# A change to a kernel

A Trainium2 kernel in Tile. Each change is traced through the code before it is run; then its result is given, and at the end why.

## The inputs

From the reference program:

~~~python
D_MODEL = 1024
BATCH = 1
SEQ = 512
DEPTH = 2
HEAD_DIM = 64
ROPE_THETA = 10000.0
BLOCK = 128
NORM_EPS = 1e-6
NEG_INF = -1e30
DA_HEADS = D_MODEL // (2 * HEAD_DIM)
DA_QK = DA_HEADS * 2 * HEAD_DIM
DA_V = DA_HEADS * 2 * HEAD_DIM
WINDOW = 128
SW_HEADS = D_MODEL // HEAD_DIM
SW_KV_HEADS = 4
SW_GROUP = SW_HEADS // SW_KV_HEADS
FFN_HIDDEN = ((8 * D_MODEL // 3 + 255) // 256) * 256
N_A = DEPTH // 2
N_B = DEPTH - N_A
kernel_name = 'yoco_diffattn_swa_sink_hybrid'
_drawn_inputs = setup_inputs
def setup_inputs(seed: int = 0) -> dict:
    key = jax.random.key(seed)
    ks = jax.random.split(key, 24)
    f32 = jnp.float32
    def w(k, shape, fan_in):
        return jax.random.normal(k, shape, f32) * (fan_in ** -0.5)
    def gain(k, shape):
        return 1.0 + 0.02 * jax.random.normal(k, shape, f32)
    x = jax.random.normal(ks[0], (BATCH, SEQ, D_MODEL), f32)
    offset = jax.random.randint(ks[1], (BATCH, 1), 0, 4096, dtype=jnp.int32)
    positions = jnp.arange(SEQ, dtype=jnp.int32)[None, :] + offset
    return {
        'x': x,
        'positions': positions,
        'attn_norm': gain(ks[2], (DEPTH, D_MODEL)),
        'ffn_norm': gain(ks[3], (DEPTH, D_MODEL)),
        'w_gate_up': w(ks[4], (DEPTH, D_MODEL, 2 * FFN_HIDDEN), D_MODEL),
        'w_down': w(ks[5], (DEPTH, FFN_HIDDEN, D_MODEL), FFN_HIDDEN),
        'da_w_qkv': w(ks[6], (N_A, D_MODEL, 2 * DA_QK + DA_V), D_MODEL),
        'da_q_norm': gain(ks[7], (N_A, 2, HEAD_DIM)),
        'da_k_norm': gain(ks[8], (N_A, 2, HEAD_DIM)),
        'da_lambda': 0.1 * jax.random.normal(ks[9], (N_A, 4, HEAD_DIM), f32),
        'da_subln': gain(ks[10], (N_A, 2 * HEAD_DIM)),
        'da_w_o': w(ks[11], (N_A, DA_V, D_MODEL), DA_V),
        'kv_norm': gain(ks[12], (D_MODEL,)),
        'w_kv': w(ks[13], (D_MODEL, 2 * SW_KV_HEADS * HEAD_DIM), D_MODEL),
        'k_norm': gain(ks[14], (HEAD_DIM,)),
        'sw_w_q': w(ks[15], (N_B, D_MODEL, SW_HEADS * HEAD_DIM), D_MODEL),
        'sw_q_norm': gain(ks[16], (N_B, HEAD_DIM)),
        'sw_sinks': 0.5 * jax.random.normal(ks[17], (N_B, SW_HEADS), f32),
        'sw_w_o': w(ks[18], (N_B, SW_HEADS * HEAD_DIM, D_MODEL), SW_HEADS * HEAD_DIM),
    }
def setup_inputs(seed=0):
    import zlib
    import numpy as np
    out = dict(_drawn_inputs(seed))
    spreads = {}
    factors = {'ffn_norm': 3.415,
     'da_q_norm': 3.642,
     'da_k_norm': 3.502,
     'da_lambda': 3.51,
     'da_subln': 3.241,
     'kv_norm': 8.0,
     'k_norm': 8.0,
     'sw_q_norm': 8.0,
     'sw_sinks': 56.484}
    for name, (base, spread) in spreads.items():
        noise = np.random.default_rng([zlib.crc32(name.encode()), seed]).standard_normal(out[name].shape)
        drawn = base * np.exp(spread * noise) if base else spread * noise
        out[name] = __import__('jax').numpy.asarray(drawn.astype(out[name].dtype))
    for name, factor in factors.items():
        out[name] = (out[name] * factor).astype(out[name].dtype)
    return out
~~~

## The kernel

This version passes the check below.

~~~python
import math
from contextlib import ExitStack
import concourse.bass as bass
import concourse.tile as tile
from concourse import mybir
from concourse.masks import make_identity
from concourse._compat import with_exitstack
F32 = mybir.dt.float32
F32R = mybir.dt.float32r
I32 = mybir.dt.int32
AF = mybir.ActivationFunctionType
ALU = mybir.AluOpType
AX = mybir.AxisListType
PSUM = bass.MemoryType.PSUM
P = 128
S = 512
NT = S // P
D = 1024
KT = D // P
HD = 64
FFN = 2816
NQ = FFN // 256
EPS = 1e-6
NEG = -1e30
SCALE = 0.125
LAM0 = 0.8 - 0.6 * math.exp(-0.3 * 0)
BOOST = 400
RAWB = 3
HLB = 4
def two_pi_parts():
    rest, parts = 2.0 * math.pi, []
    for _ in range(5):
        e = math.floor(math.log2(rest))
        step = 2.0 ** (e - 7)
        part = math.floor(rest / step) * step
        parts.append(part)
        rest -= part
    parts.append(rest)
    return parts
@with_exitstack
def tile_yoco_hybrid(
    ctx: ExitStack,
    tc: tile.TileContext,
    x_in: bass.AP,
    positions: bass.AP,
    attn_norm: bass.AP,
    ffn_norm: bass.AP,
    w_gate_up: bass.AP,
    w_down: bass.AP,
    da_w_qkv: bass.AP,
    da_q_norm: bass.AP,
    da_k_norm: bass.AP,
    da_lambda: bass.AP,
    da_subln: bass.AP,
    da_w_o: bass.AP,
    kv_norm: bass.AP,
    w_kv: bass.AP,
    k_norm: bass.AP,
    sw_w_q: bass.AP,
    sw_q_norm: bass.AP,
    sw_sinks: bass.AP,
    sw_w_o: bass.AP,
    inv_freq: bass.AP,
    out: bass.AP,
):
    nc = tc.nc
    count = [0]
    def nm(s):
        count[0] += 1
        return f"{s}_{count[0]}"
    cp = ctx.enter_context(tc.tile_pool(name="cp", bufs=1))
    xp = ctx.enter_context(tc.tile_pool(name="xp", bufs=1))
    wp = ctx.enter_context(tc.tile_pool(name="wp", bufs=1))
    sp = ctx.enter_context(tc.tile_pool(name="sp", bufs=1))
    ps = ctx.enter_context(tc.tile_pool(name="ps", bufs=1, space=PSUM))
    def acc(tag="acc"):
        return ps.tile([P, 512], F32, name=nm("acc"), tag=tag, bufs=4)
    def att():
        return ps.tile([P, 512], F32, name=nm("att"), tag="att", bufs=4)
    def small(shape, tag, bufs=4, dt=F32):
        return sp.tile(shape, dt, name=nm(tag), tag=tag, bufs=bufs)
    xs = xp.tile([P, NT, D], F32, name="xs")
    xv = x_in[0].rearrange("(t p) d -> p t d", p=P)
    for t in range(NT):
        eng = nc.sync if t % 2 == 0 else nc.scalar
        eng.dma_start(out=xs[:, t, :], in_=xv[:, t, :])
    grow = wp.tile([25, P], F32, name="grow", tag="raw", bufs=RAWB)
    nc.gpsimd.dma_start(out=grow[0:16, :], in_=attn_norm.rearrange("l (k p) -> (l k) p", p=P))
    nc.gpsimd.dma_start(out=grow[16:24, :], in_=kv_norm.rearrange("(k p) -> k p", p=P))
    nc.gpsimd.dma_start(out=grow[24:25, :], in_=da_subln)
    ident = cp.tile([P, P], F32, name="ident")
    make_identity(nc, ident)
    gps = att()
    nc.tensor.transpose(gps[:, 0:25], grow, ident[0:25, 0:25])
    gT = cp.tile([P, 25], F32, name="gT")
    nc.vector.tensor_copy(gT, gps[:, 0:25])
    gsub = cp.tile([P, 1], F32, name="gsub")
    nc.vector.tensor_scalar(gsub, gT[:, 24:25], 1.0 - LAM0, None, op0=ALU.mult)
    def rsq(dst, v, shape, eng=None):
        eng = eng or nc.vector
        n = shape[1]
        y = small([P, 32], "rsq_y", bufs=2)[:, 0:n]
        w = small([P, 32], "rsq_w", bufs=2)[:, 0:n]
        eng.tensor_scalar(w.bitcast(I32), v.bitcast(I32), 1, None, op0=ALU.logical_shift_right)
        eng.tensor_scalar(y.bitcast(I32), w.bitcast(I32), -1.0, float(0x5F3759DF), op0=ALU.mult, op1=ALU.add)
        for it in range(3):
            eng.tensor_tensor(w, y, y, op=ALU.mult)
            eng.scalar_tensor_tensor(w, w, -0.5, v, op0=ALU.mult, op1=ALU.mult)
            eng.scalar_tensor_tensor(dst if it == 2 else y, w, 1.5, y, op0=ALU.add, op1=ALU.mult)
    def load_w(src, a, b, gains=None, lo_eng=None):
        lo_eng = lo_eng or nc.vector
        with tc.high_priority(offset=BOOST):
            raw = wp.tile([P, a, b], F32, name=nm("raw"), tag="raw", bufs=RAWB)
            nc.sync.dma_start(out=raw, in_=src)
            hi = wp.tile([P, a, b], F32R, name=nm("hi"), tag="hi", bufs=HLB)
            lo = wp.tile([P, a, b], F32R, name=nm("lo"), tag="lo", bufs=HLB)
            if gains is None:
                nc.scalar.copy(hi, raw)
                lo_eng.tensor_tensor(lo, raw, hi.bitcast(F32), op=ALU.subtract)
            else:
                for i in range(a):
                    nc.scalar.activation(hi[:, i, :], raw[:, i, :], AF.Copy, scale=gains[i])
                    lo_eng.scalar_tensor_tensor(
                        lo[:, i, :], raw[:, i, :], gains[i], hi[:, i, :].bitcast(F32),
                        op0=ALU.mult, op1=ALU.subtract,
                    )
        return hi, lo
    def mm3(dst, sh, sl, mh, ml, start, stop):
        nc.tensor.matmul(dst, sh, mh, start=start, stop=False)
        nc.tensor.matmul(dst, sh, ml, start=False, stop=False)
        nc.tensor.matmul(dst, sl, mh, start=False, stop=stop)
    def split_evac(hi, lo, src):
        nc.scalar.copy(hi, src)
        nc.vector.tensor_tensor(lo, src, hi.bitcast(F32), op=ALU.subtract)
    def new_hT():
        hh = xp.tile([P, KT, S], F32R, name=nm("hTh"), tag="hTh", bufs=1)
        hl = xp.tile([P, KT, S], F32R, name=nm("hTl"), tag="hTl", bufs=1)
        return hh, hl
    def transpose_in(hT, src, t, halves=(0, 1)):
        for h in halves:
            pt = att()
            for j in range(4):
                k = 4 * h + j
                nc.tensor.transpose(pt[:, j * P:(j + 1) * P], src[:, k * P:(k + 1) * P], ident)
            sl = (slice(None), slice(4 * h, 4 * h + 4), slice(t * P, (t + 1) * P))
            split_evac(hT[0][sl], hT[1][sl], pt.rearrange("p (j q) -> p j q", q=P))
    def gemm_tok(units, hT, width, kts, per_unit, tag="acc"):
        pts = [acc(tag) for _ in range(NT)]
        for k in range(kts):
            hi, lo = units[k // per_unit]
            for t in range(NT):
                tk = slice(t * P, (t + 1) * P)
                mm3(pts[t][:, 0:width], hT[0][:, k, tk], hT[1][:, k, tk],
                    hi[:, k % per_unit, :], lo[:, k % per_unit, :], k == 0, k == kts - 1)
        return pts
    junk = sp.tile([P, D], F32, name="junk")
    def sumsq(dst, src):
        nc.scalar.activation(junk, src, AF.Square, accum_out=dst)
    hT = new_hT()
    ssx = cp.tile([P, NT], F32, name="ssx")
    rx = cp.tile([P, NT], F32, name="rx")
    rx2 = cp.tile([P, NT], F32, name="rx2")
    def row_stats():
        for t in range(NT):
            sumsq(ssx[:, t:t + 1], xs[:, t, :])
        nc.vector.tensor_scalar(ssx, ssx, 1.0 / D, EPS, op0=ALU.mult, op1=ALU.add)
        rsq(rx, ssx, [P, NT])
        nc.vector.scalar_tensor_tensor(rx2, rx, 1.0 / HD, rx, op0=ALU.mult, op1=ALU.mult)
    for t in range(NT):
        transpose_in(hT, xs[:, t, :], t)
    row_stats()
    ones = cp.tile([P, 2], F32, name="ones")
    nc.gpsimd.memset(ones, 1.0)
    maskD = cp.tile([P, 512], F32, name="maskD")
    nc.gpsimd.memset(maskD, 0.0)
    nc.gpsimd.affine_select(out=maskD[:, 384:512], in_=maskD[:, 384:512], pattern=[[-1, P]],
                            compare_op=ALU.is_ge, fill=NEG, base=0, channel_multiplier=1)
    maskS = cp.tile([P, 256], F32, name="maskS")
    nc.gpsimd.memset(maskS, 0.0)
    nc.gpsimd.affine_select(out=maskS[:, 0:P], in_=maskS[:, 0:P], pattern=[[1, P]],
                            compare_op=ALU.is_gt, fill=NEG, base=0, channel_multiplier=-1)
    nc.gpsimd.affine_select(out=maskS[:, P:256], in_=maskS[:, P:256], pattern=[[-1, P]],
                            compare_op=ALU.is_ge, fill=NEG, base=0, channel_multiplier=1)
    cosd = cp.tile([P, NT, 32], F32, name="cosd")
    sind = cp.tile([P, NT, 32], F32, name="sind")
    Cd = cp.tile([P, NT, 2, P], F32, name="Cd")
    Sd = cp.tile([P, NT, 2, P], F32, name="Sd")
    gsw = cp.tile([P, 2, HD], F32, name="gsw")
    nlam = cp.tile([P, 1], F32, name="nlam")
    sinkb = cp.tile([P, 16], F32, name="sinkb")
    nc.gpsimd.dma_start(out=sinkb, in_=sw_sinks[0].partition_broadcast(P))
    with tc.tile_pool(name="init", bufs=1) as ip:
        posi = ip.tile([P, NT], I32, name="posi")
        nc.gpsimd.dma_start(out=posi, in_=positions.rearrange("o (t p) -> p (o t)", p=P))
        invb = ip.tile([P, 32], F32, name="invb")
        nc.gpsimd.dma_start(out=invb, in_=inv_freq[0].partition_broadcast(P))
        gda = ip.tile([P, 2, P], F32, name="gda")
        nc.gpsimd.dma_start(out=gda[:, 0, :], in_=da_q_norm[0].rearrange("c e -> (c e)").partition_broadcast(P))
        nc.gpsimd.dma_start(out=gda[:, 1, :], in_=da_k_norm[0].rearrange("c e -> (c e)").partition_broadcast(P))
        nc.gpsimd.dma_start(out=gsw[:, 0, :], in_=sw_q_norm[0].partition_broadcast(P))
        nc.gpsimd.dma_start(out=gsw[:, 1, :], in_=k_norm.partition_broadcast(P))
        lamb = ip.tile([P, 4, HD], F32, name="lamb")
        nc.gpsimd.dma_start(out=lamb.rearrange("p a b -> p (a b)"),
                            in_=da_lambda[0].rearrange("a b -> (a b)").partition_broadcast(P))
        posf = ip.tile([P, NT], F32, name="posf")
        nc.vector.tensor_copy(posf, posi)
        ang = ip.tile([P, NT, 32], F32, name="ang")
        nc.vector.tensor_tensor(ang, posf.unsqueeze(2).to_broadcast([P, NT, 32]),
                                invb.unsqueeze(1).to_broadcast([P, NT, 32]), op=ALU.mult)
        magic = 1.5 * 2.0 ** 23
        turns = ip.tile([P, NT, 32], F32, name="turns")
        nc.vector.tensor_scalar(turns, ang, 1.0 / (2.0 * math.pi), magic, op0=ALU.mult, op1=ALU.add)
        nc.vector.tensor_scalar(turns, turns, -magic, None, op0=ALU.add)
        for part in two_pi_parts():
            nc.vector.scalar_tensor_tensor(ang, turns, -part, ang, op0=ALU.mult, op1=ALU.add)
        lim = 3.1415925
        nc.vector.tensor_scalar(ang, ang, lim, -lim, op0=ALU.min, op1=ALU.max)
        nc.scalar.activation(sind, ang, AF.Sin)
        nc.vector.scalar_tensor_tensor(turns, ang, -1.0, ang, op0=ALU.mult, op1=ALU.min)
        nc.vector.tensor_scalar(turns, turns, math.pi / 2, None, op0=ALU.add)
        nc.scalar.activation(cosd, turns, AF.Sin)
        for j in range(2):
            for c in range(4):
                gv = gda[:, j, c * 32:(c + 1) * 32].unsqueeze(1).to_broadcast([P, NT, 32])
                nc.gpsimd.tensor_tensor(Cd[:, :, j, c * 32:(c + 1) * 32], cosd, gv, op=ALU.mult)
                nc.gpsimd.tensor_tensor(Sd[:, :, j, c * 32:(c + 1) * 32], sind, gv, op=ALU.mult)
                if c % 2 == 1:
                    sl = Sd[:, :, j, c * 32:(c + 1) * 32]
                    nc.gpsimd.tensor_scalar(sl, sl, -1.0, None, op0=ALU.mult)
        lprod = ip.tile([P, 2, HD], F32, name="lprod")
        nc.vector.tensor_tensor(lprod, lamb[:, 0::2, :], lamb[:, 1::2, :], op=ALU.mult)
        lsum = ip.tile([P, 2], F32, name="lsum")
        nc.vector.tensor_reduce(out=lsum, in_=lprod, axis=AX.X, op=ALU.add)
        nc.scalar.activation(lsum, lsum, AF.Exp)
        nc.vector.tensor_tensor(nlam, lsum[:, 1:2], lsum[:, 0:1], op=ALU.subtract)
        nc.vector.tensor_scalar(nlam, nlam, -LAM0, None, op0=ALU.add)
    def head_stats(ap, ts, groups):
        n = NT * groups
        ss = small([P, 32], "hss", bufs=2)[:, 0:n].rearrange("p (t g) -> p t g", g=groups)
        for t in range(NT):
            sq = ap.tile([P, 512], F32, name=nm("sq"), tag="u", bufs=3)[:, 0:groups * HD]
            nc.scalar.activation(sq, ts[t], AF.Square)
            nc.vector.tensor_reduce(out=ss[:, t, :], in_=sq.rearrange("p (g e) -> p g e", e=HD), axis=AX.X, op=ALU.add)
        nc.vector.tensor_tensor(ss, ss, rx2.unsqueeze(2).to_broadcast([P, NT, groups]), op=ALU.mult)
        flat = ss.rearrange("p t g -> p (t g)")
        nc.vector.tensor_scalar(flat, flat, EPS, None, op0=ALU.add)
        scl = small([P, 32], "hscl", bufs=2)[:, 0:n]
        rsq(scl, flat, [P, n])
        scl3 = scl.rearrange("p (t g) -> p t g", g=groups)
        nc.vector.tensor_tensor(scl3, scl3, rx.unsqueeze(2).to_broadcast([P, NT, groups]), op=ALU.mult)
        return scl3
    def rope(ap, t, scl, groups, C, Sn, view):
        t3 = t.rearrange("p (g e) -> p g e", e=HD)
        nc.vector.tensor_tensor(t3, t3, scl.unsqueeze(2).to_broadcast([P, groups, HD]), op=ALU.mult)
        u = ap.tile([P, 512], F32, name=nm("u"), tag="u", bufs=3)[:, 0:groups * HD]
        nc.gpsimd.tensor_tensor(view(u), view(t), Sn, op=ALU.mult)
        nc.vector.tensor_tensor(view(t), view(t), C, op=ALU.mult)
        u3 = u.rearrange("p (g e) -> p g e", e=HD)
        tds = []
        for g in range(0, groups, 4):
            td = ap.tile([P, 4, 2, HD], F32, name=nm("td"), tag="td", bufs=3)
            gs = slice(g, g + 4)
            nc.vector.tensor_tensor(td[:, :, 0, 0:32], t3[:, gs, 0:32], u3[:, gs, 32:64], op=ALU.add)
            nc.vector.tensor_tensor(td[:, :, 0, 32:64], t3[:, gs, 32:64], u3[:, gs, 0:32], op=ALU.add)
            nc.scalar.copy(td[:, :, 1, :], td[:, :, 0, :])
            tds.append(td)
        return tds
    def dup_transpose(td, g0):
        pt = att()
        for g in range(4):
            nc.tensor.transpose(pt[:, g * P:(g + 1) * P], td[g0 // 4][:, g].rearrange("p a e -> p (a e)"), ident)
        return pt
    def q_evac(ap, pt):
        qh = ap.tile([P, 512], F32R, name=nm("qh"), tag="qh", bufs=2)
        ql = ap.tile([P, 512], F32R, name=nm("ql"), tag="ql", bufs=2)
        split_evac(qh, ql, pt)
        return qh, ql
    def k_evac(kT, t, pt):
        src = pt.rearrange("p (g q) -> p g q", q=P)
        dst = kT[:, :, t * P:(t + 1) * P]
        nc.scalar.copy(dst, src)
        nc.vector.tensor_tensor(dst[HD:P], src[HD:P], dst[HD:P].bitcast(F32), op=ALU.subtract)
    wq3 = da_w_qkv[0].rearrange("(k p) (s n) -> p k s n", p=P, s=3)
    def da_attention(ap, pair, qk_pts, v_gemm):
        ts = []
        for t in range(NT):
            tt = ap.tile([P, 512], F32, name=nm("t"), tag="t", bufs=4)
            nc.scalar.copy(tt, qk_pts[t])
            ts.append(tt)
        scl = head_stats(ap, ts, 8)
        v_pts = v_gemm()
        vs = []
        for t in range(NT):
            vh = ap.tile([P, 256], F32R, name=nm("vh"), tag="vh", bufs=5)
            vl = ap.tile([P, 256], F32R, name=nm("vl"), tag="vl", bufs=5)
            nc.scalar.activation(vh, v_pts[t][:, 0:256], AF.Copy, scale=rx[:, t:t + 1])
            nc.vector.scalar_tensor_tensor(vl, v_pts[t][:, 0:256], rx[:, t:t + 1], vh.bitcast(F32),
                                           op0=ALU.mult, op1=ALU.subtract)
            vs.append((vh, vl))
        kT = ap.tile([P, 4, S], F32R, name=nm("kT"), tag="kT", bufs=1)
        outs = []
        for hf in range(2):
            aT = []
            for h in range(2):
                aT.append([[ap.tile([P, 2, 256], F32R, name=nm("aT"), tag=f"aT{e}", bufs=4) for _ in range(1 + hf)] for e in range(2)])
            for i in (2 * hf, 2 * hf + 1):
                n = (i + 1) * P
                def view(z):
                    return z.rearrange("p (j h e) -> p j h e", j=2, h=2)
                C = Cd[:, i].unsqueeze(2).to_broadcast([P, 2, 2, P])
                Sn = Sd[:, i].unsqueeze(2).to_broadcast([P, 2, 2, P])
                td = rope(ap, ts[i], scl[:, i, :], 8, C, Sn, view)
                k_evac(kT, i, dup_transpose(td, 4))
                qh, ql = q_evac(ap, dup_transpose(td, 0))
                mx = small([P, 4], "mx")
                sm = small([P, 4], "sm")
                sb = []
                for h in range(2):
                    sh = ap.tile([P, 2, 512], F32, name=nm("s"), tag="s", bufs=3)
                    for c in range(2):
                        g = 2 * h + c
                        pt = att()
                        gq = slice(g * P, (g + 1) * P)
                        nc.tensor.matmul(pt[:, 0:n], qh[:, gq], kT[:, g, 0:n], start=True, stop=False)
                        nc.tensor.matmul(pt[:, 0:n], ql[:, gq], kT[:, g, 0:n], start=False, stop=True)
                        nc.vector.tensor_tensor_reduce(
                            out=sh[:, c, 0:n], in0=pt[:, 0:n], in1=maskD[:, 512 - n:512], scale=1.0, scalar=-3e38,
                            op0=ALU.add, op1=ALU.max, accum_out=mx[:, g:g + 1])
                    sb.append(sh)
                nc.vector.tensor_scalar(mx, mx, -SCALE, None, op0=ALU.mult)
                for h in range(2):
                    for c in range(2):
                        g = 2 * h + c
                        nc.scalar.activation(sb[h][:, c, 0:n], sb[h][:, c, 0:n], AF.Exp, bias=mx[:, g:g + 1],
                                             scale=SCALE, accum_out=sm[:, g:g + 1])
                rs = small([P, 4], "rs")
                nc.vector.reciprocal(rs, sm)
                cl = small([P, 2], "cl")
                nc.vector.tensor_scalar(cl, rs[:, 1::2], nlam, None, op0=ALU.mult)
                for h in range(2):
                    p0, p1 = sb[h][:, 0, 0:n], sb[h][:, 1, 0:n]
                    nc.vector.tensor_scalar(p0, p0, rs[:, 2 * h:2 * h + 1], None, op0=ALU.mult)
                    nc.vector.scalar_tensor_tensor(p0, p1, cl[:, h:h + 1], p0, op0=ALU.mult, op1=ALU.add)
                    pt = att()
                    for j in range(i + 1):
                        nc.tensor.transpose(pt[:, j * P:(j + 1) * P], p0[:, j * P:(j + 1) * P], ident)
                    for jp in range(0, i + 1, 2):
                        w = min(2, i + 1 - jp)
                        sl = (slice(None), slice(0, w), slice((i % 2) * P, (i % 2) * P + P))
                        split_evac(aT[h][0][jp // 2][sl], aT[h][1][jp // 2][sl],
                                   pt[:, jp * P:(jp + w) * P].rearrange("p (j q) -> p j q", q=P))
            po = att()
            for h in range(2):
                nj = 2 + 2 * hf
                for j in range(nj):
                    lo_c = P if j == nj - 1 else 0
                    mm3(po[:, h * 256 + lo_c:(h + 1) * 256],
                        vs[j][0][:, h * P:(h + 1) * P], vs[j][1][:, h * P:(h + 1) * P],
                        aT[h][0][j // 2][:, j % 2, lo_c:256], aT[h][1][j // 2][:, j % 2, lo_c:256], j == 0, j == nj - 1)
            osb = ap.tile([P, 512], F32, name=nm("osb"), tag="osb", bufs=3)
            nc.scalar.copy(osb, po)
            osq = ap.tile([P, 512], F32, name=nm("osq"), tag="osb", bufs=3)
            nc.scalar.activation(osq, osb, AF.Square)
            pss = att()
            for m in range(4):
                nc.tensor.matmul(pss[:, 2 * m:2 * m + 2], osq[:, m * P:(m + 1) * P], ones, start=True, stop=True)
            so = small([P, 4], "so")
            nc.vector.tensor_scalar(so, pss[:, 0:8:2], 1.0 / P, EPS, op0=ALU.mult, op1=ALU.add)
            ro = small([P, 4], "ro")
            rsq(ro, so, [P, 4])
            pb = att()
            for m in range(4):
                nc.tensor.transpose(pb[:, m * P:(m + 1) * P], ro[:, m:m + 1].to_broadcast([P, P]), ident)
            nc.vector.scalar_tensor_tensor(osb, osb, gsub, pb, op0=ALU.mult, op1=ALU.mult)
            oh = ap.tile([P, 2, 256], F32R, name=nm("oh"), tag="oh", bufs=4)
            ol = ap.tile([P, 2, 256], F32R, name=nm("ol"), tag="ol", bufs=4)
            ov = osb.rearrange("p (h q) -> p h q", h=2)
            nc.scalar.copy(oh, ov)
            nc.vector.tensor_tensor(ol, ov, oh.bitcast(F32), op=ALU.subtract)
            outs.append((oh, ol))
        return outs
    def o_proj(w, pieces, k0, nk):
        wv = w.rearrange("(k p) n -> p k n", p=P)
        units = {}
        for j in range(0, nk, 2):
            for n in range(2):
                units[j, n] = load_w(wv[:, k0 + j:k0 + j + 2, n * 512:(n + 1) * 512], 2, 512)
        for t in range(NT):
            for n in range(2):
                pt = acc()
                for j in range(nk):
                    sh, sl = pieces(j, t)
                    hi, lo = units[j - j % 2, n]
                    mm3(pt, sh, sl, hi[:, j % 2, :], lo[:, j % 2, :], j == 0, j == nk - 1)
                xsl = xs[:, t, n * 512:(n + 1) * 512]
                nc.vector.tensor_tensor(xsl, xsl, pt, op=ALU.add)
    with tc.tile_pool(name="da", bufs=1, reuse_waits="tile") as ap:
        g0 = [gT[:, k:k + 1] for k in range(KT)]
        o_all = []
        for pair in range(4):
            cs = slice(pair * 256, (pair + 1) * 256)
            def qk_gemm():
                units = []
                for k in range(0, KT, 2):
                    with tc.high_priority(offset=BOOST):
                        raw = wp.tile([P, 2, 512], F32, name=nm("raw"), tag="raw", bufs=RAWB)
                        for s in range(2):
                            nc.sync.dma_start(out=raw[:, :, s * 256:(s + 1) * 256], in_=wq3[:, k:k + 2, s, cs])
                        hi = wp.tile([P, 2, 512], F32R, name=nm("hi"), tag="hi", bufs=HLB)
                        lo = wp.tile([P, 2, 512], F32R, name=nm("lo"), tag="lo", bufs=HLB)
                        for i in range(2):
                            nc.scalar.activation(hi[:, i, :], raw[:, i, :], AF.Copy, scale=g0[k + i])
                            nc.vector.scalar_tensor_tensor(lo[:, i, :], raw[:, i, :], g0[k + i],
                                                           hi[:, i, :].bitcast(F32), op0=ALU.mult, op1=ALU.subtract)
                    units.append((hi, lo))
                return gemm_tok(units, hT, 512, KT, 2)
            def v_gemm():
                units = [load_w(wq3[:, k:k + 4, 2, cs], 4, 256, g0[k:k + 4]) for k in range(0, KT, 4)]
                return gemm_tok(units, hT, 256, KT, 4)
            o_all.append(da_attention(ap, pair, qk_gemm(), v_gemm))
        for half in range(2):
            def pieces(j, t):
                oh, ol = o_all[2 * half + j // 2][t // 2]
                tk = slice((t % 2) * P, (t % 2) * P + P)
                return oh[:, j % 2, tk], ol[:, j % 2, tk]
            o_proj(da_w_o[0], pieces, 4 * half, 4)
    def ffn(layer, final):
        wu = w_gate_up[layer].rearrange("(k p) n -> p k n", p=P)
        wd = w_down[layer].rearrange("(k p) n -> p k n", p=P)
        with tc.tile_pool(name=f"ffn{layer}", bufs=1, reuse_waits="tile") as fp:
            gb = fp.tile([P, D], F32, name=nm("gb"), tag="gb")
            nc.gpsimd.dma_start(out=gb, in_=ffn_norm[layer].partition_broadcast(P))
            hT = new_hT()
            for t in range(NT):
                ss = small([P, 1], "fss")
                sumsq(ss, xs[:, t, :])
                nc.vector.tensor_scalar(ss, ss, 1.0 / D, EPS, op0=ALU.mult, op1=ALU.add)
                rr = small([P, 1], "frr")
                rsq(rr, ss, [P, 1])
                xn = fp.tile([P, D], F32, name=nm("xn"), tag="xn", bufs=2)
                nc.vector.scalar_tensor_tensor(xn, xs[:, t, :], rr, gb, op0=ALU.mult, op1=ALU.mult)
                transpose_in(hT, xn, t)
            def up_tile(pt, unit, col, c0, c1):
                for k in range(KT):
                    hi, lo = unit[k // 4]
                    cl = slice(col * P, (col + 1) * P)
                    mm3(pt[:, c0:c1], hi[:, k % 4, cl], lo[:, k % 4, cl],
                        hT[0][:, k, c0:c1], hT[1][:, k, c0:c1], k == 0, k == KT - 1)
            def gate(pg, pu):
                sg = fp.tile([P, S], F32, name=nm("sg"), tag="sg", bufs=2)
                nc.scalar.activation(sg, pg, AF.Silu)
                nc.vector.tensor_tensor(sg, sg, pu, op=ALU.mult)
                ah = fp.tile([P, S], F32R, name=nm("ah"), tag="ah", bufs=13)
                al = fp.tile([P, S], F32R, name=nm("al"), tag="al", bufs=13)
                nc.scalar.copy(ah, sg)
                nc.vector.tensor_tensor(al, sg, ah.bitcast(F32), op=ALU.subtract)
                return ah, al
            for part, quads in enumerate((range(0, 6), range(6, NQ))):
                acts = []
                for q in quads:
                    gu = [[load_w(wu[:, k:k + 4, b + q * 256:b + (q + 1) * 256], 4, 256) for k in (0, 4)]
                          for b in (0, FFN)]
                    if q == 0:
                        pts = [acc() for _ in range(4)]
                        for c0 in (0, 256):
                            for m in range(4):
                                up_tile(pts[m], gu[m % 2], m // 2, c0, c0 + 256)
                        for m in range(2):
                            acts.append(gate(pts[2 * m], pts[2 * m + 1]))
                    else:
                        for m in range(2):
                            pg, pu = acc(), acc()
                            up_tile(pg, gu[0], m, 0, S)
                            up_tile(pu, gu[1], m, 0, S)
                            acts.append(gate(pg, pu))
                base = quads[0] * 2
                for n in range(2):
                    ns = slice(n * 512, (n + 1) * 512)
                    units = [load_w(wd[:, base + j:base + j + 2, ns], 2, 512) for j in range(0, len(acts), 2)]
                    pts = [acc("att" if n else "acc") for _ in range(NT)]
                    for j, (ah, al) in enumerate(acts):
                        hi, lo = units[j // 2]
                        for t in range(NT):
                            tk = slice(t * P, (t + 1) * P)
                            mm3(pts[t], ah[:, tk], al[:, tk], hi[:, j % 2, :], lo[:, j % 2, :],
                                j == 0, j == len(acts) - 1)
                    for t in range(NT):
                        xsl = xs[:, t, ns]
                        nc.vector.tensor_tensor(xsl, xsl, pts[t], op=ALU.add)
                        if final and part == 1:
                            nc.sync.dma_start(out=out[0].rearrange("(t p) d -> p t d", p=P)[:, t, ns], in_=xsl)
    ffn(0, False)
    with tc.tile_pool(name="sw", bufs=1, reuse_waits="tile") as ap:
        Cs = ap.tile([P, NT, 2, HD], F32, name="Cs")
        Ss = ap.tile([P, NT, 2, HD], F32, name="Ss")
        for j in range(2):
            for c in range(2):
                gv = gsw[:, j, c * 32:(c + 1) * 32].unsqueeze(1).to_broadcast([P, NT, 32])
                nc.gpsimd.tensor_tensor(Cs[:, :, j, c * 32:(c + 1) * 32], cosd, gv, op=ALU.mult)
                nc.gpsimd.tensor_tensor(Ss[:, :, j, c * 32:(c + 1) * 32], sind, gv, op=ALU.mult)
                if c % 2 == 1:
                    sl = Ss[:, :, j, c * 32:(c + 1) * 32]
                    nc.gpsimd.tensor_scalar(sl, sl, -1.0, None, op0=ALU.mult)
        hT = new_hT()
        for h in range(2):
            for t in range(NT):
                transpose_in(hT, xs[:, t, :], t, (h,))
        row_stats()
        gq = [gT[:, 8 + k:9 + k] for k in range(KT)]
        gkv = [gT[:, 16 + k:17 + k] for k in range(KT)]
        vpad = [ap.tile([P, NT, 9, HD], F32R, name=nm("vpad"), tag=f"vpad{e}") for e in range(2)]
        for e in range(2):
            nc.gpsimd.memset(vpad[e][:, :, 0::2, :].bitcast(F32), 0.0)
        kT = ap.tile([P, 4, S], F32R, name=nm("kT"), tag="kTs")
        def gemm512(wv, c0, gains):
            units = [load_w(wv[:, k:k + 2, c0:c0 + 512], 2, 512, gains[k:k + 2]) for k in range(0, KT, 2)]
            return gemm_tok(units, hT, 512, KT, 2)
        def copy_out(pts, width):
            ts = []
            for t in range(NT):
                tt = ap.tile([P, 512], F32, name=nm("t"), tag="t", bufs=4)[:, 0:width]
                nc.scalar.copy(tt, pts[t][:, 0:width])
                ts.append(tt)
            return ts
        def view(z):
            return z.rearrange("p (g e) -> p g e", e=HD)
        pts = gemm512(w_kv.rearrange("(k p) n -> p k n", p=P), 0, gkv)
        for t in range(NT):
            src = pts[t][:, 256:512].rearrange("p (g e) -> p g e", e=HD)
            dh = vpad[0][:, t, 1::2, :]
            nc.scalar.activation(dh, src, AF.Copy, scale=rx[:, t:t + 1])
            nc.vector.scalar_tensor_tensor(vpad[1][:, t, 1::2, :], src, rx[:, t:t + 1], dh.bitcast(F32),
                                           op0=ALU.mult, op1=ALU.subtract)
        ts = copy_out(pts, 256)
        scl = head_stats(ap, ts, 4)
        for t in range(NT):
            C = Cs[:, t, 1, :].unsqueeze(1).to_broadcast([P, 4, HD])
            Sn = Ss[:, t, 1, :].unsqueeze(1).to_broadcast([P, 4, HD])
            k_evac(kT, t, dup_transpose(rope(ap, ts[t], scl[:, t, :], 4, C, Sn, view), 0))
        wqv = sw_w_q[0].rearrange("(k p) n -> p k n", p=P)
        o_all = {}
        for ch in range(2):
            ts = copy_out(gemm512(wqv, ch * 512, gq), 512)
            scl = head_stats(ap, ts, 8)
            for i in range(NT):
                C = Cs[:, i, 0, :].unsqueeze(1).to_broadcast([P, 8, HD])
                Sn = Ss[:, i, 0, :].unsqueeze(1).to_broadcast([P, 8, HD])
                td = rope(ap, ts[i], scl[:, i, :], 8, C, Sn, view)
                blocks = (i - 1, i) if i else (0,)
                nb = len(blocks)
                n = nb * P
                po = att()
                for kk in range(2):
                    kv = 2 * ch + kk
                    qh, ql = q_evac(ap, dup_transpose(td, 4 * kk))
                    mx = small([P, 4], "mx")
                    sm = small([P, 4], "sm")
                    sb = ap.tile([P, 4, 256], F32, name=nm("s"), tag="s", bufs=3)
                    for pr in range(2):
                        pt = att()
                        for e in range(2):
                            g = 2 * pr + e
                            cs = slice(e * 256, e * 256 + n)
                            gsl = slice(g * P, (g + 1) * P)
                            kap = kT[:, kv, blocks[0] * P:blocks[0] * P + n]
                            nc.tensor.matmul(pt[:, cs], qh[:, gsl], kap, start=True, stop=False)
                            nc.tensor.matmul(pt[:, cs], ql[:, gsl], kap, start=False, stop=True)
                            nc.vector.tensor_tensor_reduce(
                                out=sb[:, g, 0:n], in0=pt[:, cs], in1=maskS[:, 256 - n:256], scale=1.0, scalar=-3e38,
                                op0=ALU.add, op1=ALU.max, accum_out=mx[:, g:g + 1])
                    sk = sinkb[:, 4 * kv:4 * kv + 4]
                    nc.vector.scalar_tensor_tensor(mx, mx, SCALE, sk, op0=ALU.mult, op1=ALU.max)
                    es = small([P, 4], "es")
                    nc.vector.tensor_tensor(es, sk, mx, op=ALU.subtract)
                    nc.vector.tensor_scalar(mx, mx, -1.0, None, op0=ALU.mult)
                    nc.scalar.activation(es, es, AF.Exp)
                    for g in range(4):
                        nc.scalar.activation(sb[:, g, 0:n], sb[:, g, 0:n], AF.Exp, bias=mx[:, g:g + 1], scale=SCALE,
                                             accum_out=sm[:, g:g + 1])
                    nc.vector.tensor_tensor(sm, sm, es, op=ALU.add)
                    rs = small([P, 4], "rs")
                    nc.vector.reciprocal(rs, sm)
                    nc.gpsimd.tensor_tensor(sb[:, :, 0:n], sb[:, :, 0:n], rs.unsqueeze(2).to_broadcast([P, 4, n]), op=ALU.mult)
                    pT = []
                    for b in range(nb):
                        pt = att()
                        for g in range(4):
                            col = (g % 2) * 256 + (g // 2) * P
                            nc.tensor.transpose(pt[:, col:col + P], sb[:, g, b * P:(b + 1) * P], ident)
                        ph = ap.tile([P, 512], F32R, name=nm("ph"), tag="ph", bufs=2)
                        pl = ap.tile([P, 512], F32R, name=nm("pl"), tag="pl", bufs=2)
                        split_evac(ph, pl, pt)
                        pT.append((ph, pl))
                    for b, blk in enumerate(blocks):
                        for e in range(2):
                            c0 = (2 * kv + 1 - e) * HD
                            vf = [vpad[z][:, blk].rearrange("p a e -> p (a e)")[:, c0:c0 + P] for z in range(2)]
                            es_ = slice(e * 256, (e + 1) * 256)
                            mm3(po[:, kk * 256:(kk + 1) * 256], vf[0], vf[1], pT[b][0][:, es_], pT[b][1][:, es_],
                                b == 0 and e == 0, b == nb - 1 and e == 1)
                oh = ap.tile([P, 4, P], F32R, name=nm("oh"), tag="oh", bufs=4)
                ol = ap.tile([P, 4, P], F32R, name=nm("ol"), tag="ol", bufs=4)
                split_evac(oh, ol, po.rearrange("p (h q) -> p h q", q=P))
                o_all[ch, i] = (oh, ol)
        for ch in range(2):
            o_proj(sw_w_o[0], lambda j, t: tuple(z[:, j, :] for z in o_all[ch, t]), 4 * ch, 4)
    ffn(1, True)
_INS = ['x', 'positions', 'attn_norm', 'ffn_norm', 'w_gate_up', 'w_down', 'da_w_qkv', 'da_q_norm', 'da_k_norm',
        'da_lambda', 'da_subln', 'da_w_o', 'kv_norm', 'w_kv', 'k_norm', 'sw_w_q', 'sw_q_norm', 'sw_sinks', 'sw_w_o']
_OUTS = [((1, 512, 1024), 'float32')]
def _inv_freq():
    import numpy as np
    e = np.arange(0, 64, 2, dtype=np.float32) / np.float32(64)
    p = np.array([np.float32(10000.0 ** float(v)) for v in e], np.float32)
    return (np.float32(1.0) / p).reshape(1, 32)
def kernel(**inputs):
    import numpy as _np
    import concourse.bacc as _bacc
    import concourse.tile as _tile
    from concourse import mybir as _mybir
    from concourse.bass_utils import run_bass_kernel_spmd as _run
    nc = _bacc.Bacc("TRN2", target_bir_lowering=False, num_devices=1)
    arrays, args = {}, []
    for name in _INS + ['inv_freq']:
        a = _np.ascontiguousarray(inputs[name] if name in inputs else _inv_freq())
        arrays[f"in_{name}_dram"] = a
        args.append(nc.dram_tensor(f"in_{name}_dram", a.shape, _mybir.dt.from_np(a.dtype), kind="ExternalInput").ap())
    for i, (shape, dtype) in enumerate(_OUTS):
        dt = _mybir.dt.from_np(_np.dtype(dtype))
        args.append(nc.dram_tensor(f"out_{i}_dram", shape, dt, kind="ExternalOutput").ap())
    with _tile.TileContext(nc) as tc:
        tile_yoco_hybrid(tc, *args)
    r = _run(nc, [arrays], core_ids=[0])
    return r.results[0]["out_0_dram"]
~~~

## The check

Each version is built for the chip and then run in the instruction-level simulator with its race detector on. The run must end, and the outputs must be finite and agree with the reference within bounds. A version can fail by a data race, a semaphore race, a deadlock, NaN or inf, wrong values, a read of memory that it has not written, or a refusal by the build. The simulator fills memory that was never written with NaN and refuses most reads of bytes that still belong to an earlier tile. Tile gives a tile its slot at its first write; tiles of one tag take their slots in the order in which the code first writes them, while other ready work may be reordered; a deadlock over slots is found when the kernel is built.

## Change 1, to the kernel above

~~~diff
--- before.py
+++ after.py
@@ -74,9 +74,9 @@
     sp = ctx.enter_context(tc.tile_pool(name="sp", bufs=1))
     ps = ctx.enter_context(tc.tile_pool(name="ps", bufs=1, space=PSUM))
     def acc(tag="acc"):
-        return ps.tile([P, 512], F32, name=nm("acc"), tag=tag, bufs=4)
+        return ps.tile([P, 512], F32, name=nm("acc"), tag="bank", bufs=8)
     def att():
-        return ps.tile([P, 512], F32, name=nm("att"), tag="att", bufs=4)
+        return ps.tile([P, 512], F32, name=nm("att"), tag="bank", bufs=8)
     def small(shape, tag, bufs=4, dt=F32):
         return sp.tile(shape, dt, name=nm(tag), tag=tag, bufs=bufs)
     xs = xp.tile([P, NT, D], F32, name="xs")
~~~

### Trace

1. The diff has one hunk with two edits.
   - `acc(tag="acc")` now returns a tile of `tag="bank", bufs=8`. Its `tag` argument is accepted and ignored, including in `acc("att" if n else "acc")`.
   - `att()` returns the same tag `bank` with `bufs=8`.
   - Shapes stay `[P, 512]` F32. SBUF tags, indices and arithmetic are untouched.

2. Space. Each tile is 512 × 4 = 2048 bytes, one bank. Before: 4 + 4 = 8 banks. After: 8 slots of one tag, also 8 banks, 16384 bytes per partition. The Trainium skill's PSUM page gives exactly 8 banks of 2 KiB. `ps` is the only PSUM pool in the kernel, so the total still fits exactly.

3. Can the merged first-write order starve a slot? Count live tiles in code order.
   - Prologue: `gps` is written, then copied to `gT`. Each `transpose_in` writes one `pt` per half and drains it with `split_evac`. One is live at a time.
   - Differential attention, pair 0: `gemm_tok` first-writes pts[0..3] at k=0 and keeps four until k=7. `nc.scalar.copy(tt, qk_pts[t])` reads all four before `v_pts = v_gemm()`, which holds four more until `vh` and `vl` are made. Only then do the attention tiles begin.
   - i=0: key transpose, query transpose, four score tiles and two probability transposes, each read before the next is needed. i=3 has the same tile count with n=512. `po`, `pss` and `pb` follow, each consumed soon after writing.
   - Pair 3 repeats this, then `o_proj` uses one tile per (t, n).
   The peak in this part is four.

4. FFN. For q=0, `pts = [acc() for _ in range(4)]` keeps four until the gates. For q=1 to 10, `pg, pu` keep two. In the down projection, n=0 holds four until `tensor_tensor(xsl, xsl, pts[t], ...)`, and n=1 holds four after that. Even with both halves in flight the demand is eight, and in code order it is four. The lost tag distinction therefore costs no required slot.

5. Sliding-window part: does the early `po = att()` reserve a bank and break rotation? Its slot comes at the first `mm3(po[:, kk * 256:...])`, not at the call. With i=1, kk=0, five tiles precede that write: one query transpose, two score tiles, two probability transposes. All are drained by then. During kk=1, `po` stays live while five more are written in turn, each evacuated. At most a few coexist, and even strict rotation would reach only the fifth slot beyond `po`.

6. Could boosted `load_w` work form a cycle with the merged tag? `hi` and `lo` have four buffers, and the next gemm's units can occupy them while its matmuls wait for banks. Those banks are held by tiles earlier in code order. Their readers are `nc.scalar.copy`, the DVE subtraction and similar, needing SBUF tiles whose allocations also precede. The earliest unfinished instruction never waits on a later tile, since every tag is filled in first-write order. In code order four weight units suffice for a gemm of four. FFN up uses four units per q, released by that q's matmuls. The down projection of part 0 has six units, but its j loop releases unit 0 before unit 4 is needed. No cycle appears.

7. Accumulation bits. A bank may now go from transposes to a long matmul group. Every group opens with `start=True`; the PSUM page states that this clears the bits over the bank in the written quadrants and overwrites. Where two groups share a tile, the first is complete before the second starts, for example: da `po` runs h=0 then h=1, sw `po` kk=0 then kk=1, and q=0 columns 0:256 end before 256:512. No group from another tile enters a live bank.

8. Stale bytes. Could a narrower tile read its predecessor? Value gemm writes and reads 0:256. `gps` uses 0:25. `pss` writes 0:8 and reads 0:8:2. Scores use the same `pt[:, 0:n]` or `pt[:, cs]` in write and read. The i=0 window transposes still fill columns 0, 256, 128 and 384. `po` is filled in both halves. All reads are covered.

9. Bank hazards. A reused bank may now pass from ACT and DVE readers of a gemm to a PE transpose. Tile's release depends on all accessors, and neither helper nor pool removes that wait. Engines are still PE write, ACT or DVE read; GpSimd sees no PSUM.

10. Weighing: no fault was found. The riskiest access is the kk=1 transposes sharing slots with live `po`; `bufs=8` against a live set of at most a few closes it. Schedule and timing may shift, values should not. The forecast is a pass.

Verdict before the run: it passes the check (chance of passing: 92 in 100).

### Result

The version deadlocked.

~~~text
DeadlockException: Deadlock detected!
Tile oh_426_2222 (needed by I-2224, InstTensorCopy from kernel.py::378) is waiting for a slot of tag 'oh' of pool 'da' (bufs=4); all of that tag's slots are held by oh_112_760, oh_169_984, oh_269_1491, oh_326_1715.
Tile hi_663_3319 (needed by I-3321, InstTensorCopy from kernel.py::118) is waiting for a slot of tag 'hi' of pool 'wp' (bufs=4); all of that tag's slots are held by hi_643_3183, hi_646_3189, hi_649_3195, hi_652_3201.
Tile raw_671_3335 (needed by I-3336, InstDMACopy from kernel.py::114) is waiting for a slot of tag 'raw' of pool 'wp' (bufs=3); all of that tag's slots are held by raw_662_3317, raw_665_3323, raw_668_3329.
Tile td_614_3050 (needed by I-3051, InstTensorTensor from kernel.py::263) is waiting for a slot of tag 'td' of pool 'da' (bufs=3); all of that tag's slots are held by td_594_2969, td_595_2973, td_613_3046.
Tile osq_576_2924 (needed by I-2925, InstActivation from kernel.py::363) is waiting for a slot of tag 'osb' of pool 'da' (bufs=3); all of that tag's slots are held by osb_418_2191, osb_475_2415, osb_575_2922.
If the tiles on a line above must be live at the same time, raise bufs= for their tag or give some of them another tag.
  line 631, in kernel: with _tile.TileContext(nc) as tc:
~~~

## Trying a fix

Tag `oh` of pool `da` has four slots. Pairs 0 and 1 fill them (oh_112, oh_169, oh_269, oh_326), and their last readers are in `o_proj`, coded after pair 3. Pair 2's oh_426 waits, so osb_418 and osb_475 stay; with osb_575 they fill `osb`, and osq_576 waits. Its reader would write pair 3's `pss`. With separate tags, `o_proj` could write its `acc` tiles ahead of that `att` tile. The line `tag="bank", bufs=8` in `acc` puts them behind it, which closes a cycle; hi_663 and raw_671 queue behind. A repair can put each `o_proj` before the tiles that need its slots. More `oh` buffers would cost unmeasured SBUF. The window part has the same slip: eight `oh` tiles, four slots, `o_proj` after both `ch`.

~~~diff
--- before.py
+++ after.py
@@ -419,5 +419,7 @@
                 return gemm_tok(units, hT, 256, KT, 4)
             o_all.append(da_attention(ap, pair, qk_gemm(), v_gemm))
-        for half in range(2):
+            if pair % 2 == 0:
+                continue
+            half = pair // 2
             def pieces(j, t):
                 oh, ol = o_all[2 * half + j // 2][t // 2]
@@ -603,5 +605,4 @@
                 split_evac(oh, ol, po.rearrange("p (h q) -> p h q", q=P))
                 o_all[ch, i] = (oh, ol)
-        for ch in range(2):
             o_proj(sw_w_o[0], lambda j, t: tuple(z[:, j, :] for z in o_all[ch, t]), 4 * ch, 4)
     ffn(1, True)
~~~

Four `oh` and four `ol` tiles are now live at most, and their readers precede the fifth in code. Each `o_proj` needs exactly four weight units. The additions to `xs` keep their order, and `hT` and `rx` are made before them. No buffer is added. The down projection still writes up to six units ahead of its matmuls, but those matmuls need only earlier bank tiles and release unit 0. A hidden scheduling cycle is the remaining risk, and a small one. Chance of passing: 91 in 100.

The patched version passed the check.

The run confirms that the patched version builds and passes in the simulator; it was not run on a chip. The patch cures the fault and keeps the merged tag. It gives up the freedom of pair 2's gemm to take banks and weight slots before half 0 of `o_proj`. The window move was not tested alone, so neither its need nor its effect is proven. The window's "same slip" is the same count of tiles, not a deadlock that was shown. There the stalled `split_evac` keeps only the four `po` tiles of `ch` 1, four of eight banks, and no later bank tile of the attention needs an `oh` slot.

## Why change 1 failed

The deciding rule is stated by the check: tiles of one tag are first written in code order. An order within a tag thus becomes a dependency between phases. Separate tags protected these lines before the change: on `acc`, `o_proj` followed only pair 3's gemm tiles, already evacuated, so it could overtake the stalled attention and free `oh`.

On a chip. The build stops while the instructions are being ordered, so no program exists and nothing reaches a chip.

The trace in hindsight. Step 6 went wrong: "The earliest unfinished instruction never waits on a later tile, since every tag is filled in first-write order." Code-order filling does not make releases come in code order. The step took the needed SBUF tiles as safe because their "allocations also precede", and never asked whether their slots are released by an instruction later in the code.

Step 3 stopped at the PSUM peak, with "Pair 3 repeats this, then `o_proj` uses one tile per (t, n)". Four live banks is a count in code order, and this kernel could not run in code order: 4 pairs × 2 = 8 `oh` tiles met `bufs=4` before any `o_proj`. That multiplication, from `tag="oh", bufs=4` and the position of `for half in range(2)`, shows that `o_proj` had to overtake attention. Following `osb` with `bufs=3` would then have shown the shared tag forbidding it. Step 4's "The lost tag distinction therefore costs no required slot" checks only the FFN, and step 10's pass rests on these counts. The patched version makes the differential attention's `oh` count fit code order.

To carry over. When two tags are merged, first find other tags whose tiles outnumber `bufs` before their reader is traced. There a later phase must overtake an earlier one, and the merged tag's first-write order can forbid it even when the merged tag has ample slots.
